# A change to a kernel

A Trainium2 kernel in raw Bass. Each change is traced through the code before it is run; then its result is given, and at the end why.

## The inputs

From the reference program:

~~~python
D_MODEL = 1024
BATCH = 1
SEQ = 512
DEPTH = 1
HEAD_DIM = 64
ATTN_HEADS = 8
ATTN_KV_HEADS = 2
ATTN_GROUP = ATTN_HEADS // ATTN_KV_HEADS
RET_HEADS = 8
ATTN_WIDTH = ATTN_HEADS * HEAD_DIM
KV_WIDTH = ATTN_KV_HEADS * HEAD_DIM
RET_WIDTH = RET_HEADS * HEAD_DIM
MIX_WIDTH = ATTN_WIDTH + RET_WIDTH
IN_PROJ = ATTN_WIDTH + 2 * KV_WIDTH + 4 * RET_WIDTH
WINDOW = 128
BLOCK = 128
RET_CHUNK = 128
ROPE_THETA = 10000.0
D_FF = -(-8 * D_MODEL // (3 * 256)) * 256
EPS = 1e-6
NEG_INF = -1e30
D_FF_2 = 2816
MLSTM_HEADS = 4
MLSTM_DQK = 128
MLSTM_DV = 256
MLSTM_CHUNK = 64
CONV_WIDTH = 4
FOX_HEADS = 16
FOX_DH = 64
FOX_BLOCK = 128
N_MOD = 9
MLSTM_QK = MLSTM_HEADS * MLSTM_DQK
MLSTM_V = MLSTM_HEADS * MLSTM_DV
FOX_W = FOX_HEADS * FOX_DH
MIX_SPLITS = (MLSTM_QK, MLSTM_QK, MLSTM_V, MLSTM_V, MLSTM_HEADS, MLSTM_HEADS, FOX_W, FOX_W, FOX_W, FOX_HEADS, D_MODEL, D_MODEL)
MIX_WIDTH_2 = 2 * MLSTM_QK + 2 * MLSTM_V + 2 * MLSTM_HEADS + 3 * FOX_W + FOX_HEADS + 2 * D_MODEL
def setup_inputs(seed=0):
    out = dict(first_inputs(seed))
    for name, value in second_inputs(seed + 1).items():
        if name != "x":
            out[name + "_2"] = value
    return out
def setup_inputs(seed=0):
    import zlib
    import numpy as np
    out = dict(_drawn_inputs(seed))
    spreads = {}
    factors = {'attn_norm_w': 2.814,
     'q_norm_w': 8.0,
     'k_norm_w': 8.0,
     'attn_sink': 8.0,
     'ret_norm_w': 6.735,
     'ffn_norm_w': 4.19,
     'b_ada_2': 4.579,
     'ffn1_norm_g_2': 8.0,
     'mix_norm_g_2': 8.0,
     'conv_b_2': 64.0,
     'mlstm_norm_g_2': 64.0,
     'fox_q_norm_g_2': 8.0,
     'fox_k_norm_g_2': 8.0,
     'ffn2_norm_g_2': 8.0,
     'conv_w_2': 8.0}
    for name, (base, spread) in spreads.items():
        noise = np.random.default_rng([zlib.crc32(name.encode()), seed]).standard_normal(out[name].shape)
        drawn = base * np.exp(spread * noise) if base else spread * noise
        out[name] = __import__('jax').numpy.asarray(drawn.astype(out[name].dtype))
    for name, factor in factors.items():
        out[name] = (out[name] * factor).astype(out[name].dtype)
    return out
~~~

## The kernel

This version passes the check below. Parts that the changes do not touch are left out, as marked.

~~~python
from contextlib import ExitStack
import numpy as np
import concourse.bass as bass
from concourse import mybir
F32 = mybir.dt.float32
F32R = mybir.dt.float32r
BF16 = mybir.dt.bfloat16
ALU = mybir.AluOpType
ACT = mybir.ActivationFunctionType
AX = mybir.AxisListType
P = 128
S = 512
D = 1024
KC = D // P
NB = S // P
# ... lines 16 to 57 left out
def build(nc, x_in, cols_in, const_in, rel_in, w_in, wd_in, ada_in, c_in, gates_in, out):
    ctx = ExitStack()
    with ctx:
# ... lines 61 to 309 left out
        def _(pe):
            def slab(n, s, b, uses, ih, il, chunks, first=True, last=True, ready=None, part=None):
                lo, hi = part or (0, len(chunks))
# ... lines 313 to 316 left out
                for j in range(lo, hi):
# ... lines 318 to 320 left out
                    elif ready:
# ... lines 322 to 328 left out
            def wide(name, i, per, s, ready=None, ih=xh, il=xl, part=None):
                slab(i * per + (SLAB[name] + s), s % 2, s % 2, i * (per // 2) + (TILE[name] + s) // 2, ih, il,
                     range(KC), ready=ready, part=part)
            def first_pair(r, tiles, beside=None):
# ... lines 333 to 335 left out
                for k in range(KC):
                    pe.wait_ge(sem(f"x_lo{k % 2}"), primed(r * (KC // 2) + k // 2 + 1))
                    if beside:
                        beside(k)
# ... lines 340 to 370 left out
            def win_scores(t, b):
# ... lines 372 to 375 left out
                elif t == 0:
# ... lines 377 to 463 left out
            def mixing_step(t, more=True):
                for b in range(NB):
# ... lines 466 to 469 left out
                    if b == 1:
                        wide("ret", t, 4, 1, part=(0, 3))
                        ret_turn(t, 0)
                        wide("ret", t, 4, 1, part=(3, 6))
                    elif b == 0:
                        wide("ret", t, 4, 0, part=(0, 4))
                        if t > 0:
                            ret_sum(t - 1)
                        wide("ret", t, 4, 0, part=(4, KC))
                    else:
                        for j, lo, hi in RET_BESIDE[b]:
                            wide("ret", t, 4, j, part=(lo, hi))
# ... lines 482 to 488 left out
                wide("ret", t, 4, 3, part=(0, 5))
# ... lines 490 to 493 left out
                wide("ret", t, 4, 3, part=(5, KC))
# ... lines 495 to 498 left out
            for p in range(2, N_ATT):
                wide("att", 0, 2, p, part=(0, KC // 2))
# ... lines 501 to 503 left out
                wide("att", 0, 2, p, part=(KC // 2, KC))
# ... lines 505 to 507 left out
                mixing_step(t)
            mixing_step(AH // 2 - 1, more=False)
            for s, lo, hi in ((0, 0, 2), (0, 2, KC - 1), (1, 0, KC // 2), (0, KC - 1, KC), (1, KC // 2, KC)):
                if (s, lo) == (0, 2):
                    ret_sum(AH // 2 - 1)
                wide("out", 0, 2, s, ready=("y_lo", 0), ih=yh, il=yl, part=(lo, hi))
            with pe.Fori(0, N_OUT // 2 - 1) as i:
                for s in range(2):
                    wide("out", i, 2, s + 2, ih=yh, il=yl)
            norm_sum(1)
            def ff_slab(run, i, s):
                n = SLAB[f"ff{run}"] + s
                slab(i * 4 + n, s % 2, s % 2, i * 2 + (TILE[f"ff{run}"] + s) // 2, xh, xl, range(KC))
            def ff_tiles(run):
                first_pair((1, 2, 4)[run], ((f"ff{run}", 0), (f"ff{run}", 1)))
                for s in range(2, 4):
                    ff_slab(run, 0, s)
                with pe.Fori(0, FC // 2 - 1) as i:
                    for s in range(4, 8):
                        ff_slab(run, i, s)
            ff_tiles(0)
            down(0)
            norm_sum(2)
            ff_tiles(1)
            down(1)
            norm_sum(3)
            pe.wait_ge(sem("gates_split"), 2)
            def gate_rows(k):
                for a, (w, v) in enumerate(((ghi, xh), (ghi, xl), (glo, xh))):
                    mm = nc.tensor.matmul(bank[4][0:96, :], w[:, k * 96:(k + 1) * 96], v[:, k, :], start=k == 0 and a == 0,
                                          stop=k == KC - 1 and a == 2, skip_group_check=True)
                if k == KC - 1:
                    mm.then_inc(sem("gates"), 1)
            first_pair(3, (("mlstm", 0),), gate_rows)
            def mlstm_scores(hd, b):
                pe.wait_ge(sem("m_weighted"), primed(hd * NB + max(b - 1, 0)))
                nc.tensor.matmul(bank[2 + b % 2][:, 0:S - b * P], qk[:, 1, b * P:(b + 1) * P], qk[:, 0, b * P:S],
                                 start=True, stop=True).then_inc(sem("m_scores"), 1)
            def mlstm_values(hd, b):
                pe.wait_ge(sem("m_weighted"), primed(hd * NB + (b + 1)))
                if b == 0:
                    pe.wait_ge(sem("m_emm"), hd + 1)
                    pe.wait_ge(sem("m_out"), primed(hd * 2))
                for j in range(3):
                    w = mv[:, b, j * P:(j + 1) * P] if j < 2 else ones[:]
                    mm = nc.tensor.matmul(bank[5 + j][:, b * P:S], w, sT[:, b % 2, 0:S - b * P], start=b == 0, stop=b == NB - 1,
                                          skip_group_check=True)
                mm.then_inc(sem("m_values"), 1)
            def mlstm_head(hd):
                head = sel[:, bass.ds(hd, 1), :].rearrange("p a n -> p (a n)")
                for s in range(2, 5):
                    wide("mlstm", hd, 6, s)
                for j in range(2):
                    pe.wait_ge(sem(f"evac{j}"), primed(hd * 3 + (TILE["mlstm"] // 2 + 2)))
                    transpose_values(mvT[:, j, :], bank[2 + j], "m_turned")
                wide("mlstm", hd, 6, 5, part=(0, KC // 2))
                pe.wait_ge(sem("sel_ready"), MH)
                pe.wait_ge(sem("m_rows"), 6)
                nc.tensor.matmul(bank[4][:], head, msM[:], start=True, stop=True).then_inc(sem("m_bcast"), 1)
                nc.tensor.matmul(bank[5][:], head, msm[:], start=True, stop=True).then_inc(sem("m_bcast"), 1)
                for b in range(NB):
                    tr = nc.tensor.transpose(bank[6][:, b * MH:(b + 1) * MH], arow[:, b * P:(b + 1) * P], ident[0:MH, 0:MH])
                tr.then_inc(sem("m_acol"), 1)
                wide("mlstm", hd, 6, 5, part=(KC // 2, KC))
                pe.wait_ge(sem("m_qk"), primed(hd * 2 + 2))
                pe.wait_ge(sem("m_v"), hd * 2 + 2)
                mlstm_scores(hd, 0)
                mlstm_scores(hd, 1)
                pe.wait_ge(sem("m_acols"), hd + 1)
                for b in range(NB):
                    mlstm_values(hd, b)
                    if b + 2 < NB:
                        mlstm_scores(hd, b + 2)
                wide("mlstm", hd, 6, 6)
                wide("mlstm", hd, 6, 7, part=(0, 6))
                pe.wait_ge(sem("m_sq"), hd + 1)
                nc.tensor.matmul(bank[4][:], ones[:], hsq[:, 0, :], start=True, stop=False)
                nc.tensor.matmul(bank[4][:], ones[:], hsq[:, 1, :], start=False, stop=True).then_inc(sem("m_ss"), 1)
                wide("mlstm", hd, 6, 7, part=(6, KC))
            wide("mlstm", 0, 6, 1)
# ... lines 588 to 594 stand in the diff
                    pe.wait_ge(sem("f_qk"), primed(t * 2 + 2))
                    pe.wait_ge(sem("f_sel"), t + 1)
                for e in range(2):
                    H = slice(e * DH, e * DH + DH)
                    nc.tensor.matmul(bank[2 + e][:, 0:W], fq[H, tt, b * P:W], fk[H, tt, 0:W], start=True, stop=False,
                                     skip_group_check=True)
                for e in range(2):
# ... lines 602 to 607 stand in the diff
            def fox_turn(t, k):
                b = k // 2
                pe.wait_ge(sem("probs_scaled"), primed(t * 8 + (UA + k + 1)))
                pe.wait_ge(sem("pT_copied"), t * 8 + (UA + k - 1))
                for j in range(b + 1):
                    tr = nc.tensor.transpose(bank[5 + k % 2][:, j * P:(j + 1) * P], fprob[:, k % 2, j * P:(j + 1) * P], ident[:])
                tr.then_inc(sem("pT_ready"), 1)
            def fox_values(t, b):
                pe.wait_ge(sem("pT_copied"), t * 8 + (UA + 2 * b + 2))
                if b == 0:
                    pe.wait_ge(sem("f_v"), t + 1)
                    pe.wait_ge(sem("yb_lo"), primed(t))
                for j in range(b + 1):
                    for e in range(2):
                        H = slice(e * DH, e * DH + DH)
                        mm = nc.tensor.matmul(bank[7][H, b * P:(b + 1) * P], fv[:, j, H], fpT[:, e, j * P:(j + 1) * P],
                                              start=j == 0, stop=j == b, skip_group_check=True)
                mm.then_inc(sem("values"), 2)
            def fox_sums(p, i, s, j):
                pe.wait_ge(sem(f"evac{s % 2}"), primed(i * 3 + (TILE["fox"] + s) // 2 + 1))
                if j == 1:
                    pe.wait_ge(sem("f_ln"), p * 2 + 1)
                nc.tensor.matmul(bank[4][:], blk[:], fsq[:, j, :], start=True, stop=True).then_inc(sem("f_ss"), 1)
            def fox_turn_values(t, i, s):
                pe.wait_ge(sem(f"evac{s % 2}"), primed(i * 3 + (TILE["fox"] + s) // 2 + 1))
                transpose_values(fvraw, bank[4], "f_vT")
            def fox_pair(i, tt, more=True):
                t = i * 2 + tt
                s = 3 * tt + 3
                for b in range(NB):
                    fox_turn(t, 2 * b)
# ... lines 639 to 646 stand in the diff
                            if more:
                                wide("fox", i, 6, s + j, part=(lo, hi))
                            else:
                                ih, il = (yah, yal) if j == 1 else (xh, xl)
                                wide("merge", 0, 4, j, ih=ih, il=il, ready=("m_y", 0) if j == 1 else None, part=(lo, hi))
# ... lines 652 to 659 stand in the diff
            fox_sums(0, 0, 1, 1)
            wide("fox", 0, 6, 2, part=(2, 6))
            pe.wait_ge(sem("f_rows"), 4)
            fox_scores(0, 0, 0)
            wide("fox", 0, 6, 2, part=(6, KC))
            with pe.Fori(0, FH // 4 - 1) as i:
                for tt in range(2):
                    fox_pair(i, tt)
            fox_pair(FH // 4 - 1, 0)
            fox_pair(FH // 4 - 1, 1, more=False)
            wide("merge", 0, 4, 3, ih=ybh, il=ybl, ready=("yb_lo", 0))
            with pe.Fori(0, KC - 1) as m:
                wide("merge", m, 4, 4)
                wide("merge", m, 4, 5, ih=yah, il=yal)
                wide("merge", m, 4, 6)
                wide("merge", m, 4, 7, ih=ybh, il=ybl)
            with pe.Fori(0, N_OUT // 2) as i:
                for s in range(2):
                    wide("out2", i, 2, s, ih=mgh, il=mgl, ready=("mg_lo", 0))
            norm_sum(4)
            ff_tiles(2)
            down(2)
        @block.scalar
        def _(act):
            def split(i, per, n0, k, width):
                s = (n0 + k) % 2
                act.wait_ge(sem(f"raw_in{s}"), i * (8 * per) + ((n0 + k) // 2 * 16 + 16))
                if not isinstance(i, int) or i * per + n0 + k >= 2:
                    act.wait_ge(sem("mm_done"), i * per + (n0 + k - 1))
                nc.scalar.activation(whi[:, s, 0:width], raw[:, s, 0:width], ACT.Copy).then_inc(sem("w_hi"), 1)
            def width(name):
                return DC if name.startswith("down") else WC
            def steps(name, per, count, body, after=None, i0=0):
                def ahead_in(i, last):
                    def ahead(k):
                        if last and k >= per - 2:
                            if after:
                                split(0, 2, SLAB[after], k - (per - 2), width(after))
                        else:
                            split(i, per, SLAB[name] + i0 * per + 2, k, width(name))
                    return ahead
                with act.Fori(0, count - 1) as i:
                    body(i, ahead_in(i, False))
                body(count - 1, ahead_in(count - 1, True))
            def matmuls(n):
                act.wait_ge(sem("mm_done"), n)
            def square_chunk(r, m, k):
                if r > 0 or m > 1:
                    act.wait_ge(sem("ssum"), primed(m + ((KC - 1) * r - 1)))
                nc.scalar.activation(sqn[:, k, :], chunk(h, m), ACT.Square).then_inc(sem("sq"), 1)
            def inverse_root(name, i, src, dst, width):
                nc.scalar.activation(dst, src, ACT.Ln, scale=1.0 / width, bias=epsc[:]).then_inc(sem(name + "_ln"), 1)
                act.wait_ge(sem(name + "_ln"), i + 1)
                nc.scalar.activation(dst, dst, ACT.Exp, scale=-0.5).then_inc(sem(name + "_rstd"), 1)
            def norm(r, shift=None):
                if r > 0:
                    act.preload_act_table_set("natural_log_exp_and_others")
                act.wait_ge(sem("norm_sum"), primed(r + 1))
                inverse_root("norm", r, bank[4][:], rstd[:], D)
                for c in range(KC):
                    act.wait_ge(sem("x_scaled"), KC * r + c + 1)
                    if shift is None:
                        nc.scalar.activation(xh[:, c, :], tmp[c % 3], ACT.Copy).then_inc(sem("x_hi"), 1)
                        continue
                    sh = modc[:, shift * KC + c:shift * KC + c + 1]
                    if c % 2:
                        nc.scalar.activation(tmp[c % 3], tmp[c % 3], ACT.Identity, bias=sh).then_inc(sem("x_shifted"), 1)
                        act.wait_ge(sem("x_shifted"), (r - 2) * (KC // 2) + c // 2 + 1)
                        nc.scalar.activation(xh[:, c, :], tmp[c % 3], ACT.Copy).then_inc(sem("x_hi"), 1)
                    else:
                        nc.scalar.activation(xh[:, c, :], tmp[c % 3], ACT.Identity, bias=sh).then_inc(sem("x_hi"), 1)
            act.preload_act_table_set("natural_log_exp_and_others")
            act.wait_ge(sem("ones"), 1)
            for c in range(KC):
                if c % 2 == 0:
                    act.wait_ge(sem(f"x_in{c // 2}"), 16)
                square_chunk(0, c, c % 2)
            for dst, at, n in ((ident, 0, P), (blk, P, P), (rot, 2 * P, P), (ge, 3 * P, P), (leconst, 4 * P, P),
                               (cos, 5 * P, S), (sin, 5 * P + S, S)):
                act.dma_start(dst[:], const_in[:, at:at + n]).then_inc(sem("const_in"), 16)
# ... lines 740 to 1005 left out
            def fox_values(i, s):
                matmuls(i * 6 + (SLAB["fox"] + s + 1))
                nc.scalar.activation(fvraw[:], proj[s % 2][:], ACT.Identity,
                                     bias=c1("b_fox", i * 6 + s)).then_inc(sem(f"evac{s % 2}"), 1)
# ... lines 1010 to 1022 left out
            def fox_pair(i, tt, more=True):
                t = i * 2 + tt
                s = 3 * tt + 3
# ... lines 1026 to 1044 left out
                if more:
                    fox_exps(t + 1, 0)
                    fox_exps(t + 1, 1)
                    fox_values(i, s + 2)
# ... lines 1049 to 1056 left out
            fox_values(0, 2)
            split(0, 6, SLAB["fox"], 4, WC)
            with act.Fori(0, FH // 4 - 1) as i:
                for tt in range(2):
                    fox_pair(i, tt)
# ... lines 1062 to 1090 left out
        def _(dve):
# ... lines 1092 to 1138 left out
            def rope_part(p, slot, turned, part):
                if part == 0:
# ... lines 1141 to 1145 left out
            def normed_rope(p, dst):
                for part in range(2):
                    rope_part(p, p % 2, 6, part)
# ... lines 1149 to 1153 left out
            def ret_rope(t, j, part):
                p = t * 2 + (QT + j)
                if part < 2:
                    rope_part(p, j, 4, part)
# ... lines 1158 to 1229 left out
            def mixing_step(t, more=True, tail=True):
                for b in range(NB):
# ... lines 1232 to 1241 left out
                    if b == 2:
                        for part in range(3):
                            ret_rope(t, 0, part)
                ret_queries(t)
                for part in range(3):
                    ret_rope(t, 1, part)
# ... lines 1248 to 1473 left out
            def fox_pair(i, tt, more=True):
                t = i * 2 + tt
                for b in range(NB):
# ... lines 1477 to 1479 left out
                    if more and b > 1:
                        fox_normed(t + 1, 1 - tt, b - 2)
# ... lines 1482 to 1484 left out
                if more:
                    fox_selector(t + 1, 1 - tt)
# ... lines 1487 to 1500 left out
            with dve.Fori(0, FH // 4 - 1) as i:
                for tt in range(2):
                    fox_pair(i, tt)
# ... lines 1504 to 1628 left out
~~~

## The check

Each version is built for the chip and then run in the instruction-level simulator with its race detector on. The run must end, and the outputs must be finite and agree with the reference within bounds. A version can fail by a data race, a semaphore race, a deadlock, NaN or inf, wrong values, a read of memory that it has not written, or a refusal by the build. The simulator fills memory that was never written with NaN and refuses most reads of bytes that still belong to an earlier tile.

## Change 1, to the kernel above

~~~diff
--- before.py
+++ after.py
@@ -588,7 +588,7 @@
             with pe.Fori(0, MH) as hd:
                 mlstm_head(hd)
             UA = AH * NB
-            def fox_scores(t, tt, b):
+            def fox_scores(t, tt, b, beside=lambda: None):
                 W = (b + 1) * P
                 pe.wait_ge(sem("probs"), t * 8 + (UA + 2 * b))
                 if b == 0:
@@ -602,6 +602,7 @@
                     H = slice(e * DH, e * DH + DH)
                     nc.tensor.matmul(bank[2 + e][:, 0:W], selp[H, tt, :], fsp[H, 0:W], start=False, stop=False,
                                      skip_group_check=True)
+                beside()
                 for e in range(2):
                     nc.tensor.matmul(bank[2 + e][:, W - P:W], identb[:], leb[:], start=False, stop=True,
                                      skip_group_check=True).then_inc(sem("scores"), 1)
@@ -639,8 +640,10 @@
                     fox_turn(t, 2 * b + 1)
                     if b == 0:
                         fox_turn_values(t, i, s - 1)
-                    if b + 1 < NB:
-                        fox_scores(t, tt, b + 1)
+                    if b == 0:
+                        fox_scores(t, tt, 1)
+                    elif b + 1 < NB:
+                        fox_scores(t, tt, b + 1, beside=lambda: fox_values(t, b - 1))
                     for part in BESIDE[b]:
                         if isinstance(part, tuple):
                             j, lo, hi = part
@@ -652,8 +655,10 @@
                         elif more and part < 2:
                             fox_sums(t + 1, i, s + part, part)
                         elif more:
-                            fox_scores(t + 1, 1 - tt, 0)
-                    fox_values(t, b)
+                            fox_scores(t + 1, 1 - tt, 0, beside=lambda: fox_values(t, NB - 2))
+                        else:
+                            fox_values(t, NB - 2)
+                fox_values(t, NB - 1)
             pe.wait_ge(sem("m_ln"), MH)
             fox_sums(0, 0, 0, 0)
             wide("fox", 0, 6, 2, part=(0, 2))
~~~

### Trace

1. The diff, hunk by hunk.
   - Hunk 1 gives `fox_scores` a `beside` callable, a no-op by default.
   - Hunk 2 calls it after the `selp`/`fsp` matmuls and before the `identb`/`leb` matmuls that raise `scores`. Banks 2 and 3 are then in open groups.
   - Hunk 3: block 0 issues plain scores for block 1. Blocks 1 and 2 issue scores for b + 1 with `fox_values(t, b - 1)` inside. This touches bank 7, `fpT`, `pT_copied` and `values`.
   - Hunk 4: the head-ahead scores carry `fox_values(t, NB - 2)`. An `else` calls the same function when `more` is false. `fox_values(t, NB - 1)` moves behind the block loop.

2. Does the lambda see the right `b`? It is called inside `fox_scores`, in the same Python iteration. Block 1 gives values(0), block 2 gives values(1), block 3 gives values(2), and the last call gives values(3). With `more` true, that is four calls and 8 increments per head pair, matching the base of `t * 8`. The counts hold there.

3. Do the nested groups disturb one another? Scores accumulate in banks 2 and 3, values in bank 7. By the Trainium skill's PSUM page, a first matmul clears written bits only in its own bank and the quadrants it writes. The open groups in banks 2 and 3 therefore keep their partial sums. Within bank 7, each block's column range finishes before the next starts. The numbers are not disturbed.

4. Do the turns still progress in the middle blocks? `fox_turn(t, k)` waits for `pT_copied` at base + k - 1. At block 1, turn 2 needs base + 1 and turn 3 needs base + 2, which are the copies of block 0. These fill fresh `fpT` halves and need only the previous pair's values(3), already issued. Then scores(2) waits for `probs` at base + 4, and values(0) for `pT_copied` at base + 2. Turn 4 in block 2 needs base + 3, the copy of turn 2. That copy overwrites `fpT[:, 0]`, so it must follow values(0), issued in block 1. Block 2 closes the same way with values(1). No cycle arises here.

5. Block 3 with `more` true, first pair, t = 0. Before the change, values(2) was issued at the end of block 2, ahead of turns 6 and 7. Now the tensor queue holds turn 6, turn 7, then the parts, and values(2) sits inside `fox_scores(t + 1, 1 - tt, 0, ...)`. That call starts with its waits: `probs` at base + 8, then for b == 0 `pe.wait_ge(sem("f_qk"), primed(t * 2 + 2))` and `pe.wait_ge(sem("f_sel"), t + 1)`. With head index 1, `f_sel` must reach 2. Only after these waits does `beside()` issue values(2).

6. Who supplies `f_sel` = 2? The vector program's `fox_pair` prints `if more: fox_selector(t + 1, 1 - tt)` after its `for b in range(NB)` loop. Vector must first pass every operation of its block 3. The second half of `f_qk` depends on `fox_normed(t + 1, 1 - tt, 1)`, also in block 3.

7. Does anything in vector's block 3 depend on values(2)? `fpT` has one half per e, and turn 6 is copied to the half that values(2) reads. The copy of turn 6 must wait for values(2). The copy body is left out, as are lines 1477 to 1479 and 1482 to 1484 of the vector loop. If the copy is on vector's queue, as a PSUM evacuation per block beside `fox_normed` suggests, the cycle is: tensor waits for `f_sel`, vector's selector stands behind the copy of turn 6, the copy waits for `values`, and the increment stands behind tensor's wait. By the same Trainium skill page the vector and scalar queues are strict FIFO, so the selector cannot pass the copy. If the copies are on scalar, its order against the statistics for `f_qk` decides, and those lines are left out too.

8. The last pair, `more=False`. Which entries of `BESIDE` reach the new `else`? Tuples take the first branch. For integers, `elif more and part < 2` and `elif more` are both false, so parts 0, 1 and 2 all run `fox_values(t, NB - 2)`. All three integers must exist: 0 and 1 produce `fox_sums` for both halves, and 2 produces the scores. Values(2) is thus issued three times, with 6 increments instead of 2.

9. What does the repetition do? `BESIDE` itself is left out.
   - If part 0 lies in block 1, only turns 0 to 3 have been issued while `fox_values(t, 2)` waits for `pT_copied` at base + 6. Turns 4 and 5 stand behind it on the same queue, so tensor hangs.
   - If it lies in block 2 or 3, the first call's increments release the copies of turns 6 and 7, while a later call in block 3 still reads `fpT`. That is a data race. The final `values` count is also reached before values(3), releasing an early reader of bank 7.

   Every placement fails; none lets this pair come out intact.

10. The remaining moved call, `fox_values(t, NB - 1)` behind the loop, waits for `pT_copied` at base + 8 after values(2) has been issued. That closes.

11. Weighing. The last pair is faulty in every placement of the integer parts. Earlier, in the first looped pair, the moved values(2) stands behind waits on vector work that follows the copies needing it. That would be met first and ends in a hang; block 1 placement in the last pair gives a hang too. The data race on `fpT` remains the alternative if the copies do not precede the selector chain. The forecast is a deadlock.

Verdict before the run: it deadlocks (chance of passing: 4 in 100).

### Result

The version deadlocked.

~~~text
DeadlockException: Deadlock detected!
simulate(): machine quiescent with 41 timeline(s) still parked — deadlock:
  core 0 I-4047: parked on SemWait { wait: SyncWait { sync_type: semaphore, id: 151, ant_name: Some("pT_copied"), wait_mode: sem_ge_imm, wait_value: Some(94), wait_reg: None }, receive_overhead_ns: 29 }
  core 0 I-644: parked on SemWait { wait: SyncWait { sync_type: semaphore, id: 140, ant_name: Some("w_hi"), wait_mode: sem_ge_reg, wait_value: None, wait_reg: Some("Pool_tmp_641") }, receive_overhead_ns: 35 }
  core 0 I-6519: parked on SemWait { wait: SyncWait { sync_type: semaphore, id: 149, ant_name: Some("pT_ready"), wait_mode: sem_ge_imm, wait_value: Some(93), wait_reg: None }, receive_overhead_ns: 4 }
[cut]
~~~

## Trying a fix

Steps 8 and 9 found it. The uncut part shows `pT_copied` at 94 = 88 + 6, `fox_values(7, 2)` of the `more=False` pair; `pT_ready` at 93 = 88 + 5 awaits turn 4, behind it. Values(2) must be issued once, after block 3's turns, whose waits cover 94.

~~~diff
--- before.py
+++ after.py
@@ -645,4 +645,6 @@
                     elif b + 1 < NB:
                         fox_scores(t, tt, b + 1, beside=lambda: fox_values(t, b - 1))
+                    elif not more:
+                        fox_values(t, NB - 2)
                     for part in BESIDE[b]:
                         if isinstance(part, tuple):
@@ -657,6 +659,4 @@
                         elif more:
                             fox_scores(t + 1, 1 - tt, 0, beside=lambda: fox_values(t, NB - 2))
-                        else:
-                            fox_values(t, NB - 2)
                 fox_values(t, NB - 1)
             pe.wait_ge(sem("m_ln"), MH)
~~~

In the last pair `fox_values(t, NB - 2)` now runs once, in block 3 after turn 7, which already waited for the same `pT_copied` count of base + 6. It adds no unmet wait, and the pair raises `values` by 8 again. The looped pairs keep their nesting, and the 94 shows that they got through. What remains open is a race or a wrong value that the hang hid, in the left-out copies or the reader of bank 7. Chance of passing: 90 in 100.

The patched version passed the check.

The pass confirms that the last pair's hang is gone, with `fox_values(t, NB - 2)` issued once; the patched version was not run on a chip. It cures the fault. It gives up the last pair's slot among the `BESIDE` parts, as the call now directly follows turn 7. "Must be issued once, after block 3's turns" is too strict: the kernel before the change issued it at the end of block 2 and passed.

## Why change 1 failed

A queue cannot pass a wait whose increment depends on later instructions of the same queue. That follows from the code, and the Trainium skill's page on debugging hangs names unsatisfiable semaphore waits as a cause. Before the change, `fox_values(t, b)` closed each block behind that block's two turns, so the turns whose copies it waited for were always issued first. A chip would hang too; not run.

The trace in hindsight. Steps 8 and 9 decided it: "all run `fox_values(t, NB - 2)`" and the block 1 case. Step 9 branched over placements because `BESIDE` is left out; the message settles block 1.

Step 11 ranked the wrong cause first: "in the first looped pair, the moved values(2) stands behind waits on vector work" and "That would be met first". The hang is in the last pair, and the patched version keeps that nested call and passes, so no such cycle exists. Step 7 built it on left-out copy code and the guess "If the copy is on vector's queue". Step 9's race for blocks 2 or 3 was not run.

To carry over. When a chain such as `elif more and part < 2` / `elif more` gains an `else`, list every value that falls into it once the flag is false, and check each wait there against what that same queue has already issued.
